# A change to a kernel

A Trainium2 kernel in Tile. Each change is traced through the code before it is run; then its result is given, and at the end why.

## The inputs

From the reference program:

~~~python
D_MODEL = 2048
BATCH = 1
SEQ = 256
DEPTH = 1
MIX_WIDTH = D_MODEL
HEAD_DIM = 128
DSWA_HEADS = (MIX_WIDTH // 2) // HEAD_DIM
DSWA_CONFIGS = ((128, 1), (512, 4), (2048, 16))
ROT_DIM = HEAD_DIM // 4
ROPE_THETA = 500000.0
MLA_HEADS = (MIX_WIDTH // 2) // HEAD_DIM
Q_LORA_RANK = 512
KV_LORA_RANK = 512
QK_NOPE_DIM = 128
QK_ROPE_DIM = 64
V_HEAD_DIM = 128
D_FF = 4 * D_MODEL
Q_BLOCK = 128
NORM_EPS = 1e-6
NEG_INF = -1e30
A_WIDTH = DSWA_HEADS * HEAD_DIM
IN_SPLITS = (A_WIDTH, 2 * A_WIDTH, 3 * A_WIDTH,
             3 * A_WIDTH + Q_LORA_RANK,
             3 * A_WIDTH + Q_LORA_RANK + KV_LORA_RANK)
IN_COLS = 3 * A_WIDTH + Q_LORA_RANK + KV_LORA_RANK + QK_ROPE_DIM
OUT_ROWS = DSWA_HEADS * HEAD_DIM + MLA_HEADS * V_HEAD_DIM
kernel_name = "hybrid_dilated_swa_mla_sandwich"
_drawn_inputs = setup_inputs
def setup_inputs(seed: int = 0) -> dict:
    key = jax.random.key(seed)
    ks = jax.random.split(key, 16)
    f32 = jnp.float32
    def w(k, shape, fan_in):
        return jax.random.normal(k, shape, f32) * (fan_in ** -0.5)
    def gain(k, n):
        return 1.0 + 0.05 * jax.random.normal(k, (DEPTH, n), f32)
    x = jax.random.normal(ks[0], (BATCH, SEQ, D_MODEL), f32)
    offset = jax.random.randint(ks[1], (BATCH, 1), 0, 2048, dtype=jnp.int32)
    positions = offset + jnp.arange(SEQ, dtype=jnp.int32)[None, :]
    return {
        "x": x,
        "positions": positions,
        "norm_attn_pre": gain(ks[2], D_MODEL),
        "norm_attn_post": gain(ks[3], D_MODEL),
        "w_in": w(ks[4], (DEPTH, D_MODEL, IN_COLS), D_MODEL),
        "q_latent_norm": gain(ks[5], Q_LORA_RANK),
        "kv_latent_norm": gain(ks[6], KV_LORA_RANK),
        "w_uq": w(ks[7], (DEPTH, Q_LORA_RANK, MLA_HEADS * (QK_NOPE_DIM + QK_ROPE_DIM)), Q_LORA_RANK),
        "w_ukv": w(ks[8], (DEPTH, KV_LORA_RANK, MLA_HEADS * (QK_NOPE_DIM + V_HEAD_DIM)), KV_LORA_RANK),
        "w_out": w(ks[9], (DEPTH, OUT_ROWS, D_MODEL), OUT_ROWS),
        "norm_mlp_pre": gain(ks[10], D_MODEL),
        "norm_mlp_post": gain(ks[11], D_MODEL),
        "w_up": w(ks[12], (DEPTH, D_MODEL, D_FF), D_MODEL),
        "w_down": w(ks[13], (DEPTH, D_FF, D_MODEL), D_FF),
    }
def setup_inputs(seed=0):
    import zlib
    import numpy as np
    out = dict(_drawn_inputs(seed))
    spreads = {}
    factors = {}
    for name, (base, spread) in spreads.items():
        noise = np.random.default_rng([zlib.crc32(name.encode()), seed]).standard_normal(out[name].shape)
        drawn = base * np.exp(spread * noise) if base else spread * noise
        out[name] = __import__('jax').numpy.asarray(drawn.astype(out[name].dtype))
    for name, factor in factors.items():
        out[name] = (out[name] * factor).astype(out[name].dtype)
    return out
~~~

## The kernel

This version passes the check below. Parts that the changes do not touch are left out, as marked.

~~~python
import numpy as np
import concourse.bass as bass
import concourse.tile as tile
from concourse import mybir
from concourse.masks import make_identity
F32 = mybir.dt.float32
F32R = mybir.dt.float32r
I32 = mybir.dt.int32
BF16 = mybir.dt.bfloat16
AF = mybir.ActivationFunctionType
OP = mybir.AluOpType
PSUM = bass.MemoryType.PSUM
P = 128
D = 2048
S = 256
NB = S // P
KD = D // P
HA = 8
HB = 8
NOPE = 128
RB = 64
RA = 32
QR = 512
KVR = 512
FF = 4 * D
EPS = 1e-6
THETA = 500000.0
CONFIGS = ((128, 1), (512, 4), (2048, 16))
NEG = -1e30
SCALE_A = 128.0 ** -0.5
SCALE_B = float((NOPE + RB)) ** -0.5
CW = 1024
MAGIC = 1.5 * 2.0 ** 23
PI_LO = 3.1415925
# ... lines 35 to 52 left out
RAW_BUFS, W_BUFS, W_AHEAD, AHEAD_NORM = 5, 8, 6, 4
APART = (5, 7)
FINE = 6
X_PIECES = ((2, 1, 1), (3, 2, 2), (5, 4, 3), (8, 7, 3), (11, 10, 3), (14, 13, 3))
N_WARM = 8
B_ORDER = ("k0", "k1", "q0", "k2", "q1", "k3", "q2", "q3")
OUT_PIECES = ((0, 0, 512), (1, 0, 512), (2, 0, 512), (3, 0, 256), (3, 256, 256))
DA = (3.0, 0.5, 3.0, 3.0, 4.0, 3.0, 0.5)
DB = (2.5, 0.5, 2.0, 3.0, 3.0, 2.0)
D_PAIR, D_KR = 3.5, 10.0
D_X0, D_X, D_SS, D_TAB = 8.0, 3.0, 3.0, (14.0, 20.0)
D_NORM, D_HT, D_SECOND = 4.5, 1.5, 4.0
UP_STEP = 2.4
D_BACK, D_TURN, D_NEG, D_LO, D_ADD = 12.0, 8.0, 9.0, 2.0, 26.0
SUMS_AHEAD = 2
UP_PAIRS = [(), *[("ab", "ab2", "ab"), ("ab2", "ab", "ab2")] * 2, ("ab", "ab2", "ab"), ("ab2", "ab", "raw"),
            ("ab", "raw", "raw")]
def up_steps(first, *groups):
    steps = [("k", k) for k in first]
    for i, ks in enumerate(groups):
        steps += [("w", i)] + [("k", k) for k in ks]
    return steps
THREE = up_steps(range(6, 11), (11, 12), (13,), (14, 15))
UP_STEPS = [up_steps(range(16))] + [THREE] * 7
ST = 10 * 256
N_SEVEN = [sum(w == "w" for w, _ in steps) for steps in UP_STEPS]
DOWN_SEVEN = ((7, 9, 11, 13, 15, 19, 21, 23, 27, 29), range(3, 28, 2))
AWAY = range(3, 12, 2)
LATE = 10
SHARED = [k for k in DOWN_SEVEN[0] if k in DOWN_SEVEN[1]]
GT = FF // 512
DOWN_STEPS = [[s for kp in range(2 * GT)
               for s in ([("w", kp)] if kp in ws else [("k", 2 * kp), ("k", 2 * kp + 1)])] for ws in DOWN_SEVEN]
MM = 512 / 2400 + 0.0025
TR = 0.109
class Flow:
    def __init__(self):
        self.clock = 0.0
        self.chains = []
    def start(self, gen, delay=0.0):
        c = [self.clock + delay, gen]
        self.chains.append(c)
        return c
    def spend(self, us):
        self.clock += us
    def pump(self):
        while self.chains:
            c = min(self.chains, key=lambda c: c[0])
            if c[0] > self.clock:
                return
            self._step(c)
    def _step(self, c):
        try:
            c[0] = self.clock + next(c[1])
        except StopIteration:
            self.chains.remove(c)
    def until(self, reached):
        while not reached():
            c = min(self.chains, key=lambda c: c[0])
            self.clock = max(self.clock, c[0])
            self._step(c)
    def finish(self, *chains):
        self.until(lambda: not any(c in self.chains for c in chains))
class Weights:
    def __init__(self, nc, pool, split, bufs, ahead):
        self.nc, self.pool, self.split_fn = nc, pool, split
        self.bufs, self.limit, self.ahead = bufs, bufs, ahead
        self.specs, self.tiles, self.done = [], [], []
        self.first, self.after = {}, {}
    def plan(self, *spec):
        self.specs.append(spec)
        self.done.append(False)
        return len(self.specs) - 1
    def load(self, src, w, name):
        raw = self.pool.tile([P, CW], F32, tag="raw", bufs=RAW_BUFS, name=name)
        out = raw[:, :w]
        if len(src.shape) == 3:
            out = out.rearrange("p (k n) -> p k n", k=src.shape[1])
        self.nc.sync.dma_start(out=out, in_=src)
        return raw
    def emit(self, upto):
        upto = min(upto, self.done.index(False) + self.limit, len(self.specs))
        while len(self.tiles) < upto:
            i = len(self.tiles)
            spec = self.specs[i]
            make = len(spec) == 1
            for f in self.first.pop(i, ()):
                f()
            if not make:
                src, nk, n, g = (*spec, None)[:4]
                w = nk * n
                raw = self.load(src if len(src.shape) == 3 else src.rearrange("(k p) n -> p k n", p=P), w, f"raw{i}")
                for f in self.after.pop(i, ()):
                    f()
            hi = self.pool.tile([P, CW], F32R, tag="hi", bufs=self.bufs, name=f"hi{i}")
            lo = self.pool.tile([P, CW], F32R, tag="lo", bufs=self.bufs, name=f"lo{i}")
            if make:
                spec[0](hi, lo)
                self.tiles.append((hi, lo))
                continue
            def v(t):
                return t[:, :w].rearrange("p (k n) -> p k n", k=nk)
            cuts = [(o, min(o + 512, w)) for o in range(0, w, 512)] if i < FINE else [(0, w)]
            for o, e in cuts:
                self.split_fn(hi[:, o:e], lo[:, o:e], raw[:, o:e], g)
            self.tiles.append((v(hi), v(lo)))
    def get(self, i):
        self.emit(i + 1 + self.ahead)
        return self.tiles[i]
    def free(self, i):
        self.done[i] = True
class Chunk:
    def __init__(self, weights, src, c0, n, kpts, cuts=None, plan=True):
        self.n, self.cuts = n, cuts or [(0, n)]
        self.weights, self.src, self.c0, self.kpts = weights, src, c0, kpts
        self.tiles = []
        self.nk = sum(kpts)
        if plan:
            self.plan(len(kpts))
    def plan(self, n):
        for kp in self.kpts[len(self.tiles):len(self.tiles) + n]:
            k = sum(self.kpts[:len(self.tiles)])
            src = self.src[k * P:(k + kp) * P, self.c0:self.c0 + self.n]
            self.tiles.append((self.weights.plan(src, kp, self.n), k, kp))
class TwoChunk(Chunk):
    def __init__(self, weights, src, c0s):
        self.n, self.cuts, self.nk, self.tiles = 1024, [(0, 512), (512, 512)], KD, []
        two = src[:, c0s[0]:c0s[0] + 2048].rearrange("r (c n) -> r c n", c=2)[:, :, :512]
        for k in range(KD):
            rows = two[k * P:(k + 1) * P]
            if k == 0:
                self.split = [weights.plan(rows[:, c, :], 1, 512) for c in range(2)]
                self.tiles.append((self.split, k, 1))
            else:
                self.tiles.append((weights.plan(rows, 1, 1024), k, 1))
def layer(nc, tc, io):
    flow = Flow()
    def pool(name, side, **kw):
        return tc.alloc_tile_pool(name=name, bufs=1, side=side, **kw)
    con = pool("con", "left")
    spare_con = con.tile([P, 32], F32, name="spare_con")
    wp = pool("wp", "left")
    ps = tc.alloc_tile_pool(name="ps", bufs=1, space=PSUM)
    dram = tc.alloc_tile_pool(name="dram", bufs=1, space=bass.MemoryType.DRAM)
    turn = {}
    def bank(i, name):
        return ps.tile([P, 512], F32, tag=f"bank{i}", bufs=1, name=name)
    def next_bank(first, n, name):
        k = turn[first] = turn.get(first, -1) + 1
        return bank(first + k % n, name)
    def acc_bank(name):
        return next_bank(0, 4, name)
    def tp_bank(name):
        return next_bank(4, 2, name)
    def at_bank(name):
        return next_bank(6, 2, name)
    def mm(out, a, b, start, stop, cost=MM):
        nc.tensor.matmul(out, a, b, start=start, stop=stop)
        flow.spend(cost)
    def transpose(out, a):
        nc.tensor.transpose(out, a, ident)
        flow.spend(TR)
    def split(hi, lo, src, g=None):
        if g is not None:
            return split_gain(hi, lo, src, g)
        nc.scalar.activation(hi, src, AF.Copy)
        nc.vector.tensor_tensor(out=lo, in0=src, in1=hi.bitcast(F32), op=OP.subtract)
    def split_gain(hi, lo, src, g):
        nc.scalar.activation(hi, src, AF.Copy, scale=g)
        nc.vector.scalar_tensor_tensor(
            out=lo, in0=src, scalar=g, in1=hi.bitcast(F32), op0=OP.mult, op1=OP.subtract)
    def tok(t, k, b):
        return t[:, k, b * P:(b + 1) * P]
    weights = Weights(nc, wp, split, W_BUFS, W_AHEAD)
    gcol = con.tile([P, 8 + KD], F32, name="gcol")
    w_in, K2 = io["w_in"], [2] * (KD // 2)
    ch_a = {}
    for half in range(2):
        if not half:
            ch_a[0, "qk"] = TwoChunk(weights, w_in, (0, 1024))
        for i, nm in enumerate("qkv"):
            if half or nm == "v":
                ch_a[half, nm] = Chunk(weights, w_in, i * 1024 + half * 512, 512, K2)
    ch_ckv = Chunk(weights, w_in, 3 * 1024 + QR, KVR + RB, [1] * KD, [(0, 288), (288, 288)])
    ch_cq = Chunk(weights, w_in, 3 * 1024, QR, K2)
    ch_b = []
    for what in B_ORDER:
        pr = int(what[1])
        if what[0] == "k":
            ch_b.append((what, Chunk(weights, io["w_ukv"], pr * 512, 512, [2, 2])))
        else:
            ch_b.append((what, Chunk(weights, io["w_uq"], pr * 384, 384, [2, 2])))
    ch_o = [Chunk(weights, io["w_out"], n * 512, 512, K2, plan=False) for n in range(4)]
    for n, m in ((0, 6), (1, 6), (0, 2), (1, 2), (2, 8), (3, 8)):
        ch_o[n].plan(m)
    def up_weight(j, k):
        return io["w_up"][k * P:(k + 1) * P, j * CW:(j + 1) * CW]
    late = {}
    def seven(load, targets):
        st, tt, H = {}, nc.vector.tensor_tensor, 512
        def fetch():
            ab = st["ab"] = load()
            st["a"], st["b"] = [ab[:, :CW], ab[:, CW:]] if not isinstance(ab, list) else ab
        def sums():
            ab, a, b = st["ab"], st["a"], st["b"]
            t, u = st["t"], st["u"] = targets()
            if not isinstance(ab, list):
                two = [x.rearrange("p (k n) -> p k n", n=H) for x in (t, ab)]
                tt(out=two[0], in0=two[1][:, 0:2, :], in1=two[1][:, 1:4:2, :], op=OP.add)
            else:
                for x, o in ((a, 0), (b, H)):
                    tt(out=t[:, o:o + H], in0=a[:, o:o + H], in1=x[:, H:], op=OP.add)
            tt(out=u[:, :H], in0=t[:, :H], in1=b[:, H:], op=OP.add)
            tt(out=u[:, H:], in0=u[:, :H], in1=b[:, :H], op=OP.add)
        def b11(hi, lo):
            split(hi[:, :H], lo[:, :H], st["a"][:, :H])
        return (fetch, sums), [b11] + [lambda hi, lo, n=n: split(hi, lo, st[n]) for n in "but"]
    def load_two(raw, queue, src):
        queue.dma_start(out=raw.rearrange("p (k n) -> p k n", k=2), in_=src.rearrange("(k p) n -> p k n", p=P))
        return raw
    def seven_up(j, kp):
        def load():
            if UP_PAIRS[j][kp] == "raw":
                return [weights.load(up_weight(j, 2 * kp + i), CW, f"raw_w{j}_{kp}{i}") for i in range(2)]
            return load_two(late[UP_PAIRS[j][kp]], nc.gpsimd if (j, kp) > (1, 0) else nc.sync,
                            io["w_up"][2 * kp * P:(2 * kp + 2) * P, j * CW:(j + 1) * CW])
        return seven(load, lambda: [late["up"].tile([P, CW], F32, tag="T", bufs=2, name=f"{n}{j}_{kp}") for n in "tu"])
    def down_sums(c, kp):
        q = late["st"][:, 2 * CW:2 * CW + 512]
        k = 2 * (kp % 2)
        four_sums(q, uT[kp // 2][:, k:k + 2, :].rearrange("p k s -> p (k s)"))
        left[c, kp] = q
    def down_parts(c, kp):
        st = dpl["dp"].tile([P, CW], F32R, tag="s", bufs=2, name=f"s{c}_{kp}")
        return st, [[st[:, w * 512 + i * P:w * 512 + (i + 1) * P] for w in range(2)] for i in range(4)]
    def down_split(c, kp):
        q = left[c, kp]
        st, left[c, kp] = down_parts(c, kp)
        split(st[:, :512], st[:, 512:], q)
        skeep[kp] = st
    def down_back(c, kp):
        st, left[c, kp] = down_parts(c, kp)
        nc.gpsimd.dma_start(out=st.bitcast(F32), in_=skeep[kp])
    def plan_seven(fetch_sums, fs, after, more=(), late_sums=0, last=()):
        at = max(len(weights.specs) - SUMS_AHEAD, after)
        fetch, sums = fetch_sums
        for n, f in (*more, (0, fetch), (-late_sums, sums), *((0, f) for f in last)):
            weights.first.setdefault(at - n, []).append(f)
        return [weights.plan(f) for f in fs], len(weights.specs)
    wide_u, after = [], 0
    for j in range(FF // CW):
        wide_u.append([])
        for what, k in UP_STEPS[j]:
            if what == "k":
                ts = [weights.plan(up_weight(j, k), 1, CW, *([gcol[:, 8 + k:9 + k]] if j < 2 or k >= 2 * max(N_SEVEN) else []))]
            else:
                ts, after = plan_seven(*seven_up(j, k), after, (), SUMS_AHEAD + 1 if not k and N_SEVEN[j - 1] else 0)
            wide_u[j].append((what, k, ts))
    def down_weight(c, k):
        return io["w_down"][k * P:(k + 1) * P, c * CW:(c + 1) * CW]
    def seven_down(c, kp):
        def load():
            n = DOWN_SEVEN[c].index(kp)
            raw = dpl["ab"]
            if n % 2:
                raw = late["u01" if c else "c"]
            return load_two(raw, nc.gpsimd if c or n > 1 else nc.sync, io["w_down"][2 * kp * P:(2 * kp + 2) * P, c * CW:(c + 1) * CW])
        return seven(load, lambda: [late["st"][:, i * CW:(i + 1) * CW] for i in range(2)])
    dpl, left, skeep, wide_d = {}, {}, {}, []
    for c in range(2):
        wide_d.append([])
        for what, k in DOWN_STEPS[c]:
            if what == "k":
                ts = [weights.plan(down_weight(c, k), 1, CW)]
            else:
                q, parts_q, back = [lambda c=c, k=k, f=f: f(c, k) for f in (down_sums, down_split, down_back)]
                more = {"last": (back,)} if c and k in SHARED else {"more": ((2, q), (1, parts_q))}
                ts, after = plan_seven(*seven_down(c, k), after, **more)
            wide_d[c].append((what, k, ts))
    def in_order(n, apart=(0, 0)):
        f, l = apart[0], n - apart[1]
        return ([(t, b) for b in range(NB) for t in range(f)] + [(t, b) for t in range(f, l) for b in range(NB)]
                + [(t, b) for b in range(NB) for t in range(l, n)])
    def proj(aT, chs, name, order=None, need=None, bank_of=None):
        accs = [[[(bank_of or acc_bank)(f"acc_{name}_{c}_{b}_{i}") for i in range(len(ch.cuts))] for b in range(NB)]
                for c, ch in enumerate(chs)]
        order = order or [(0, t, b) for t, b in in_order(len(chs[0].tiles))]
        left = {(c, b): len(ch.tiles) for c, ch in enumerate(chs) for b in range(NB)}
        uses = {}
        for c, t, b in order:
            ch = chs[c]
            i, k0, kp = ch.tiles[t]
            ws = [weights.get(x) for x in (i if isinstance(i, list) else [i])]
            i = i if isinstance(i, list) else [i]
            if need:
                need(k0 + kp - 1, b)
            if i[0] < FINE:
                hl = [(0, 0), (1, 0)], [(0, 1)]
            else:
                hl = [(0, 0), (0, 1), (1, 0)],
            for g, passes in enumerate(hl):
                for kk in range(kp):
                    k = k0 + kk
                    for j, (o, m) in enumerate(ch.cuts):
                        wt, o = (ws[j], 0) if len(ws) > 1 else (ws[0], o)
                        for p, (x, w) in enumerate(passes):
                            mm(accs[c][b][j][:, :m], tok(aT[x], k, b), wt[w][:, kk, o:o + m],
                               k == 0 and g == 0 and p == 0,
                               k == ch.nk - 1 and g == len(hl) - 1 and p == len(passes) - 1, MM * m / 512)
                    flow.pump()
            left[c, b] -= 1
            for x in i:
                uses[x] = uses.get(x, 0) + 1
                if uses[x] == NB:
                    weights.free(x)
            if not left[c, b]:
                yield c, b, accs[c][b]
    def rstd_of(ss, n, width, name, by=None):
        t = con.tile([P, n], F32, tag="rs_t", bufs=2, name=f"t_{name}")
        r = con.tile([P, n], F32, name=f"rstd_{name}")
        s, e = by or (1.0 / width, EPS)
        nc.vector.tensor_scalar(t, ss, s, e, op0=OP.mult, op1=OP.add)
        nc.gpsimd.tensor_tensor(out=r, in0=t, in1=neg_half.to_broadcast([P, n]), op=OP.pow)
        return r
    mix = pool("mix", "right")
    pa = pool("pa", "right")
    mixT = [mix.tile([P, HA + HB, S], F32R, name=f"mixT_{w}") for w in ("hi", "lo")]
    mix.tile([P, 64], F32, name="mix_pad")
    xT = [pa.tile([P, KD, S], F32R, name=f"xT_{w}") for w in ("hi", "lo")]
    pa.tile([P, 104], F32, name="pa_pad")
    neg_half = con.tile([P, 1], F32, name="neg_half")
    nc.gpsimd.memset(neg_half, -0.5)
    ident = con.tile([P, P], F32, name="ident")
    make_identity(nc, ident)
    warm = con.tile([P, 1], F32, name="warm")
    if N_WARM:
        zero = mix.tile([P, 512], BF16, name="zero")
        nc.vector.memset(zero, 0.0)
        wb = tp_bank("warm")
        for _ in range(N_WARM):
            nc.tensor.matmul(wb, zero[:, :P], zero, start=True, stop=True)
    def x_load(k0, nk):
        raw = wp.tile([P, CW], F32, tag="raw", bufs=RAW_BUFS, name=f"xraw{k0}")
        v = raw[:, :nk * (S + 1)].rearrange("p (k s) -> p k s", k=nk)
        nc.sync.dma_start(out=v, in_=io["xt"][k0 * P:(k0 + nk) * P, :].rearrange("(k p) s -> p k s", p=P))
        return v
    def x_piece(k0, nk):
        v = x_load(k0, nk)
        for kk in range(nk):
            k = k0 + kk
            split_gain(xT[0][:, k, :], xT[1][:, k, :], v[:, kk, :S], v[:, kk, S:S + 1])
    for i, k0, nk in X_PIECES:
        weights.first[i] = [lambda k0=k0, nk=nk: x_piece(k0, nk)]
    nc.scalar.activation(warm, neg_half, AF.Copy)
    x0 = x_load(0, 1)[:, 0]
    def x_first():
        nc.vector.tensor_scalar_mul(xT[0][:, 0, :], x0[:, :S], x0[:, S:])
        nc.vector.scalar_tensor_tensor(out=xT[1][:, 0, :], in0=x0[:, :S], scalar=x0[:, S:],
                                       in1=xT[0][:, 0, :].bitcast(F32), op0=OP.mult, op1=OP.subtract)
    weights.after[0] = [x_first]
    weights.emit(2)
    xs = [mix.tile([P, D], F32, name=f"x{b}") for b in range(NB)]
    cst = mix.tile([P, 704], F32, name="cst")
    freq, bias_a, bias_b = cst[:, 0:192], cst[:, 192:448], cst[:, 448:704]
    pos_i = con.tile([P, NB], I32, name="pos_i")
    trig = mix.tile([P, 2, NB, 96], F32, name="trig")
    ss0 = con.tile([P, NB], F32, name="ss0")
    ss0h = con.tile([P, NB, 2], F32, name="ss0h")
    rstd0 = []
    def prelude():
        yield D_X0
        nc.scalar.dma_start(out=gcol, in_=io["gains"])
        for pc in range(4):
            for b in range(NB):
                c = slice(pc * 512, (pc + 1) * 512)
                nc.sync.dma_start(out=xs[b][:, c], in_=io["x"][b * P:(b + 1) * P, c])
                yield D_X
        yield D_SS
        for b in range(NB):
            for pc in range(2):
                c = slice(pc * 1024, (pc + 1) * 1024)
                junk = pa.tile([P, 1024], BF16, tag="v", name=f"junk0_{b}{pc}")
                nc.scalar.activation(junk, xs[b][:, c], AF.Square, accum_out=ss0h[:, b, pc:pc + 1])
                yield 1.5
        nc.vector.reduce_sum(ss0, ss0h, axis=mybir.AxisListType.X)
        rstd0.append(rstd_of(ss0, NB, D, "pre"))
    def tables():
        yield D_TAB[0]
        nc.scalar.dma_start(out=pos_i, in_=io["pos"])
        nc.scalar.dma_start(out=cst, in_=io["consts"])
        yield D_TAB[1]
        pos_f = con.tile([P, NB], F32, name="pos_f")
        nc.vector.tensor_copy(pos_f, pos_i)
        ang = pa.tile([P, 2, NB, 96], F32, tag="qkT", bufs=2, name="ang")
        kk_ = pa.tile([P, 2, NB, 96], F32, tag="qkT", bufs=2, name="kk_")
        for w in range(2):
            for b in range(NB):
                nc.vector.tensor_scalar_mul(ang[:, w, b, :], freq[:, w * 96:(w + 1) * 96], pos_f[:, b:b + 1])
            nc.vector.tensor_scalar(kk_[:, w], ang[:, w], 1.0 / (2 * np.pi), 0.25 * w, op0=OP.mult, op1=OP.add)
        yield 1.0
        nc.vector.tensor_scalar(kk_, kk_, MAGIC, -MAGIC, op0=OP.add, op1=OP.add)
        for c in (C1, C2, C3):
            nc.vector.scalar_tensor_tensor(out=ang, in0=kk_, scalar=-c, in1=ang, op0=OP.mult, op1=OP.add)
        yield 1.0
        nc.vector.tensor_scalar_add(ang[:, 1], ang[:, 1], float(np.pi / 2))
        nc.vector.tensor_scalar(ang, ang, PI_LO, -PI_LO, op0=OP.min, op1=OP.max)
        yield 4.0
        nc.scalar.activation(trig, ang, AF.Sin)
    def rope(tmp_pool, dst, src, half, nh, first, name):
        w = 2 * half
        def table(i, lo, hi):
            return trig[:, i, :, first + lo:first + hi].unsqueeze(2).to_broadcast([P, NB, nh, hi - lo])
        t1 = tmp_pool.tile([P, NB, nh, w], F32, tag="rp1", bufs=1, name=f"rp1_{name}")
        t2 = tmp_pool.tile([P, NB, nh, w], F32, tag="rp2", bufs=1, name=f"rp2_{name}")
        nc.vector.tensor_tensor(out=t1, in0=src, in1=table(1, 0, w), op=OP.mult)
        nc.vector.tensor_tensor(out=t2[:, :, :, :half], in0=src[:, :, :, half:], in1=table(0, 0, half), op=OP.mult)
        nc.vector.tensor_tensor(out=t2[:, :, :, half:], in0=src[:, :, :, :half], in1=table(0, half, w), op=OP.mult)
        nc.vector.tensor_tensor(out=dst, in0=t1, in1=t2, op=OP.add)
    def softmax_pv(wk, dl, sc, bias, scale, v, head, name):
        s = wk.tile([P, 384], F32, tag="s", bufs=2, name=f"s_{name}")
        st = wk.tile([P, 8], F32, tag="st", bufs=3, name=f"st_{name}")
        spans = ((0, 128, bias[:, 128:256]), (128, 384, bias))
        for i, (a, e, m) in enumerate(spans):
            nc.vector.tensor_tensor_reduce(
                out=s[:, a:e], in0=sc[:, a:e], in1=m, op0=OP.add, op1=OP.max, scale=1.0,
                scalar=-3e38, accum_out=st[:, i:i + 1])
        nc.vector.tensor_scalar_mul(st[:, 2:4], st[:, 0:2], -scale)
        yield dl[2]
        for i, (a, e, m) in enumerate(spans):
            nc.scalar.activation(s[:, a:e], s[:, a:e], AF.Exp, bias=st[:, 2 + i:3 + i], scale=scale,
                                 accum_out=st[:, 4 + i:5 + i])
        yield dl[3]
        nc.vector.reciprocal(st[:, 6:8], st[:, 4:6])
        for i, (a, e, m) in enumerate(spans):
            nc.vector.tensor_scalar_mul(s[:, a:e], s[:, a:e], st[:, 6 + i:7 + i])
        yield dl[4]
        tp = tp_bank(f"pT_{name}")
        for c in range(3):
            transpose(tp[:, c * P:(c + 1) * P], s[:, c * P:(c + 1) * P])
        pT = wk.tile([P, 384], F32, tag="pT", bufs=2, name=f"pT_{name}")
        nc.scalar.activation(pT, tp[:, :384], AF.Copy)
        yield dl[5]
        o = at_bank(f"o_{name}")
        mm(o[:, :S], v[0], pT[:, :S], True, False, 2 * MM)
        mm(o[:, P:S], v[1], pT[:, S:384], False, True, MM)
        split(mixT[0][:, head, :], mixT[1][:, head, :], o[:, :S])
    def heads_a(qkv, half, hs, after):
        while any(c in flow.chains for c in after):
            yield 0.5
        for h in hs:
            nm = f"a{half}{h}"
            tp = tp_bank(f"qkT_{nm}")
            for i, w in enumerate("qk"):
                for b in range(NB):
                    transpose(tp[:, (2 * i + b) * P:(2 * i + b + 1) * P], qkv[w][:, b, h * 128:(h + 1) * 128])
            qkT = pa.tile([P, 512], F32, tag="qkT", bufs=2, name=f"qkT_{nm}")
            nc.vector.tensor_copy(qkT, tp)
            yield DA[0]
            sc = at_bank(f"sc_{nm}")
            mm(sc[:, 0:128], qkT[:, 0:128], qkT[:, 256:384], True, True, MM)
            mm(sc[:, 128:384], qkT[:, 128:256], qkT[:, 256:512], True, True, 2 * MM)
            yield DA[1]
            yield from softmax_pv(pa, DA, sc, bias_a, SCALE_A,
                                  [qkv["v"][:, b, h * 128:(h + 1) * 128] for b in range(NB)], half * 4 + h, nm)
            yield DA[6]
    def evac_a(t, accs, nm, half):
        while pre in flow.chains:
            yield 0.5
        for b in range(NB):
            nc.scalar.activation(t[:, b, :], accs[b][0], AF.Copy, scale=rstd0[0][:, b:b + 1])
        yield 1.0
        while tab in flow.chains:
            yield 0.5
        if nm != "v":
            tv = t.rearrange("p b (h d) -> p b h d", d=128)[:, :, :, :RA]
            rope(pa, tv, tv, RA // 2, 4, 0, f"{nm}{half}")
    pre = flow.start(prelude())
    tab = flow.start(tables())
    heads, evacs = [], []
    for half in range(2):
        qkv = {}
        for nms in (("qk", "v") if not half else "qkv"):
            accs = [acc for _, _, acc in proj(xT, [ch_a[half, nms]], f"{nms}{half}",
                                              bank_of=at_bank if (half, nms) == (0, "v") else None)]
            for i, nm in enumerate(nms):
                t = pa.tile([P, NB, 512], F32, tag=nm, name=f"{nm}_{half}")
                qkv[nm] = t
                evacs.append(flow.start(evac_a(t, [[acc[i]] for acc in accs], nm, half)))
            flow.pump()
        flow.finish(*heads)
        heads = [flow.start(heads_a(qkv, half, hs, evacs), 2.0 + d) for hs, d in (((0, 1), 0.0), ((2, 3), D_PAIR))]
    lat = pool("lat", "left")
    ckv = lat.tile([P, NB, KVR + RB], F32, name="ckv")
    cq = lat.tile([P, NB, QR], F32, name="cq")
    ss1 = con.tile([P, 2, NB], F32, name="ss1")
    rstd1 = {}
    latT = {"kv": [t[:, HA + 4:, :] for t in mixT]}
    def latent(c, i, n, pl):
        for b in range(NB):
            junk = pl.tile([P, 512], BF16, tag="junk", bufs=1, name=f"junk_{n}{b}")
            nc.scalar.activation(junk, c[:, b, :512], AF.Square, accum_out=ss1[:, i, b:b + 1])
        rstd1[n] = rstd_of(ss1[:, i, :], NB, 512, n)
        cT = latT[n]
        for k2 in range(2):
            t = tp_bank(f"c{n}t_{k2}")
            for kk in range(2):
                k = 2 * k2 + kk
                for b in range(NB):
                    transpose(t[:, kk * S + b * P:kk * S + (b + 1) * P], c[:, b, k * P:(k + 1) * P])
            for kk in range(2):
                k = 2 * k2 + kk
                g = (4 if n == "kv" else 0) + k
                split_gain(cT[0][:, k, :], cT[1][:, k, :], t[:, kk * S:(kk + 1) * S], gcol[:, g:g + 1])
            yield 1.0
    for _, b, acc in proj(xT, [ch_ckv], "ckv"):
        for i in range(2):
            nc.scalar.activation(ckv[:, b, i * 288:(i + 1) * 288], acc[i][:, :288], AF.Copy, scale=rstd0[0][:, b:b + 1])
    kv_chain = flow.start(latent(ckv, 0, "kv", lat), 2.0)
    for _, b, acc in proj(xT, [ch_cq], "cq"):
        nc.scalar.activation(cq[:, b, :], acc[0], AF.Copy, scale=rstd0[0][:, b:b + 1])
    flow.finish(kv_chain, *heads)
    pa.release()
    pb = pool("pb", "right")
    krT = pb.tile([P, 2, S], F32, name="krT")
    def shared_key():
        kr = pb.tile([P, NB, 2, RB], F32, name="kr")
        for j in range(2):
            rope(pb, kr[:, :, j:j + 1, :], ckv[:, :, 512:576].unsqueeze(2), RB // 2, 1, 32, f"kr{j}")
        nc.gpsimd.memset(krT, 0.0)
        yield 3.0
        t = tp_bank("krt")
        for b in range(NB):
            transpose(t[:, b * P:(b + 1) * P], kr[:, b].rearrange("p a d -> p (a d)"))
        for j in range(2):
            nc.vector.tensor_copy(krT[j * 64:(j + 1) * 64, j, :], t[j * 64:(j + 1) * 64, :S])
    latT["q"] = [pb.tile([P, 4, S], F32R, name=f"cqT_{w}") for w in ("hi", "lo")]
    pb.tile([P, 104], F32, name="pb_pad")
    q_chain = flow.start(latent(cq, 1, "q", pb), 2.0)
    kr_chain = flow.start(shared_key(), D_KR)
    kT = pb.tile([P, HB, S], F32, name="kT")
    vB = pb.tile([P, NB, HB, 128], F32, name="vB")
    def keys(pr, kb):
        t = tp_bank(f"kt{pr}")
        for h in range(2):
            for b in range(NB):
                transpose(t[:, h * S + b * P:h * S + (b + 1) * P], kb[:, b, h, :])
        nc.vector.tensor_copy(kT[:, 2 * pr:2 * pr + 2, :], t.rearrange("p (h s) -> p h s", h=2))
        yield 0
    def pair_b(pr, qb, after):
        qv = qb.rearrange("p b (h d) -> p b h d", d=192)
        qr = pb.tile([P, NB, 2, RB], F32, tag="qr", bufs=1, name=f"qr{pr}")
        rope(pb, qr, qv[:, :, :, 128:192], RB // 2, 2, 32, f"qr{pr}")
        yield 1.0
        t = tp_bank(f"qt{pr}")
        for h in range(2):
            for b in range(NB):
                transpose(t[:, h * S + b * P:h * S + (b + 1) * P], qv[:, b, h, :128])
        qT = pb.tile([P, 2, S], F32, tag="qT", bufs=2, name=f"qT{pr}")
        nc.vector.tensor_copy(qT, t.rearrange("p (h s) -> p h s", h=2))
        yield 1.5
        t = tp_bank(f"qrt{pr}")
        for b in range(NB):
            transpose(t[:, b * P:(b + 1) * P], qr[:, b].rearrange("p a d -> p (a d)"))
        qrT = pb.tile([P, S], F32, tag="qrT", bufs=2, name=f"qrT{pr}")
# ... lines 617 to 621 left out
        def head(j):
            h = 2 * pr + j
            sc = at_bank(f"sc_b{h}")
            for o, b in ((0, 0), (128, 1)):
                n = (b + 1) * P
                qs = slice(b * P, (b + 1) * P)
                mm(sc[:, o:o + n], qT[:, j, qs], kT[:, h, :n], True, False, (b + 1) * MM)
                mm(sc[:, o:o + n], qrT[:, qs], krT[:, j, :n], False, True, (b + 1) * MM)
            yield DB[1]
            yield from softmax_pv(pb, DB, sc, bias_b, SCALE_B, [vB[:, b, h, :] for b in range(NB)], HA + h, f"b{h}")
        second = flow.start(head(1), D_PAIR)
        yield from head(0)
# ... lines 634 to 636 left out
    for what, ch in ch_b:
        pr = int(what[1])
        if what[0] == "k":
            kb = pb.tile([P, NB, 2, 128], F32, tag="kb", bufs=1, name=f"kb{pr}")
            for _, b, acc in proj(latT["kv"], [ch], f"ukv{pr}"):
                av = acc[0].rearrange("p (h w d) -> p h w d", h=2, w=2)
                nc.scalar.activation(kb[:, b], av[:, :, 0, :], AF.Copy, scale=rstd1["kv"][:, b:b + 1])
                nc.scalar.activation(vB[:, b, 2 * pr:2 * pr + 2, :], av[:, :, 1, :], AF.Copy, scale=rstd1["kv"][:, b:b + 1])
            k_chain[pr] = flow.start(keys(pr, kb), 2.0)
        else:
            flow.finish(q_chain)
            qb = pb.tile([P, NB, 384], F32, tag="qb", bufs=2, name=f"qb{pr}")
            for _, b, acc in proj(latT["q"], [ch], f"uq{pr}"):
                nc.scalar.activation(qb[:, b, :], acc[0][:, :384], AF.Copy, scale=rstd1["q"][:, b:b + 1])
            after = [kr_chain, k_chain[pr]] + ([pair_chain[pr - 1]] if pr else [])
            pair_chain[pr] = flow.start(pair_b(pr, qb, after), 2.0)
    ssy = [con.tile([P, 4], F32, name=f"ssy{b}") for b in range(NB)]
    ssx = [con.tile([P, 4], F32, name=f"ssx{b}") for b in range(NB)]
    gg4, gg = con.tile([P, 4], F32, name="gg4"), con.tile([P, 1], F32, name="gg")
    ssr = [con.tile([P, 2], F32, name=f"ssr{b}") for b in range(NB)]
    rstd2 = [None] * NB
    parts = [0] * NB
    def out_evac(n, b, a):
        po, yg, g_post = late["po"], late["yg"], late["g_post"]
        c = slice(n * 512, (n + 1) * 512)
        junk = po.tile([P, 512], BF16, tag="junk", bufs=1, name=f"junko{n}{b}")
        nc.scalar.activation(junk, a, AF.Square, accum_out=ssy[b][:, n:n + 1])
        nc.vector.tensor_tensor(out=yg[b][:, c], in0=a, in1=g_post[:, c], op=OP.mult)
    pw, pwi = [con.tile([P, NB], F32, name=n) for n in ("pw", "pwi")]
    pws = con.tile([P, 4, NB], F32, name="pws")
    pwk, pwn = dram.tile([P, NB], F32, name="pwk"), spare_con[:, :NB]
    xkeep = [dram.tile([P, D], F32, name=f"xkeep{b}") for b in range(NB)]
    def by_quarter(rows):
        return rows.rearrange("(t q) d -> q t d", q=4)
    def powers():
        po, g_post = late["po"], late["g_post"]
        yield 8.0
        for n in range(4):
            junk = po.tile([P, 512], BF16, tag="junk", bufs=1, name=f"junkg{n}")
# ... lines 676 to 683 left out
        nc.vector.tensor_scalar_mul(pwi, pwi, 0.5)
        nc.gpsimd.dma_start(out=pwk, in_=pwi)
        for i, (v, c) in enumerate(((pwi, 1.0 / D), (pwi, EPS), (pw, EPS))):
            nc.vector.scalar_tensor_tensor(out=pws[:, i, :], in0=v, scalar=c, in1=v, op0=OP.mult, op1=OP.mult)
        for q in range(4):
            nc.gpsimd.dma_start(out=pwn[32 * q:32 * q + 32], in_=by_quarter(pwk)[q])
        for b in range(NB):
            for c in (slice(0, CW), slice(CW, D)):
                nc.vector.tensor_scalar_mul(xs[b][:, c], xs[b][:, c], pw[:, b:b + 1])
                yield 1.5
    def residual(b):
# ... lines 695 to 697 left out
        def update(ns):
            cs = [slice(n * 512, (n + 1) * 512) for n in ns]
            for c in cs:
                nc.vector.scalar_tensor_tensor(out=xs[b][:, c], in0=yg[b][:, c], scalar=r, in1=xs[b][:, c],
                                               op0=OP.mult, op1=OP.add)
        update((0, 1))
        yield D_NORM
        for n in range(4):
            t = tp_bank(f"ht{n}{b}")
            for k in range(4):
                transpose(t[:, k * P:(k + 1) * P], xs[b][:, n * 512 + k * P:n * 512 + (k + 1) * P])
            tv = t.rearrange("p (k s) -> p k s", k=4)
            if n in (0, 1):
                update((n + 2,))
            split(hT[0][:, 4 * n:4 * n + 4, b * P:(b + 1) * P], hT[1][:, 4 * n:4 * n + 4, b * P:(b + 1) * P], tv)
            parts[b] += 1
            yield D_HT
        nc.sync.dma_start(out=xkeep[b], in_=xs[b])
        for n in range(4):
            c = slice(n * 512, (n + 1) * 512)
            junk = po.tile([P, 512], BF16, tag="junk", bufs=1, name=f"junkx{n}{b}")
# ... lines 719 to 724 left out
    def heads_done(k, b):
        if k >= HA:
            flow.finish(pair_chain[(k - HA) // 2])
    def h_done(k, b):
        flow.until(lambda: 4 * parts[b] > k)
    res = [None] * NB
    for ns in ((0, 1), (2,), (3,)):
        if len(ns) == 2:
            order = [(c, t, b) for ts in (range(6), range(6, 8)) for c in range(2) for t in ts for b in range(NB)]
        else:
            order = [(0, t, b) for t, b in in_order(8, (0, APART[0] if ns == (3,) else 0))]
        for c, b, acc in proj(mixT, [ch_o[n] for n in ns], f"o{ns[0]}", order, heads_done):
            n = ns[c]
            if not late:
# ... lines 739 to 742 left out
                late["hT"] = [hp.tile([P, KD, S], F32R, name=f"hT_{w}") for w in ("hi", "lo")]
                po = late["po"] = pool("po", "right")
                late["g_post"] = po.tile([P, D], F32, name="g_post")
                nc.sync.dma_start(out=late["g_post"],
                                  in_=io["norm_attn_post"].partition_broadcast(P).rearrange("p o d -> p (o d)"))
                late["yg"] = [po.tile([P, D], F32, name=f"yg{b}") for b in range(NB)]
# ... lines 749 to 757 left out
    def u_tile(j):
        if j not in uT:
            if j in (0, 1, 10, 11, 12, 13):
                t2 = late["u01" if j < 2 else "ab2" if j < 12 else "ab"][:, j % 2 * CW:(j % 2 + 1) * CW]
            else:
                tag = {"tag": "T", "bufs": 2} if j > 13 else {"tag": f"uT{j}", "bufs": 1}
                t2 = late["up"].tile([P, CW], F32, name=f"uT{j}", **tag)
            uT[j] = t2.rearrange("p (k s) -> p k s", k=4)
        return uT[j]
    def up_evac(j, b, acc, order):
        yield UP_STEP * order
        if j < GT - 2:
            r = late["up"].tile([P, 512], F32, tag="r", bufs=3, name=f"r{j}_{b}")
        else:
            r = u_tile(j)[:, 2 * b:2 * b + 2, :].rearrange("p k s -> p (k s)")
        nc.scalar.activation(r, acc, AF.Relu, scale=rstd2[b])
        nc.scalar.activation(r, r, AF.Square)
        keep = dram.tile([P, 512], F32, name=f"rkeep{j}_{b}")
        nc.scalar.dma_start(out=keep.rearrange("(a t) (q c) -> (t q) a c", a=4, q=4),
                            in_=r.rearrange("m (a c) -> m a c", a=4))
        flow.start(turn_u(j, b, keep), D_BACK + (8.0 if (j, b) == (GT - 1, NB - 1) else 0.0))
    turned = set()
    def turn_u(j, b, keep):
# ... lines 781 to 783 left out
        else:
            x = late["up"].tile([P, 512], F32, tag="r", bufs=3, name=f"x{j}_{b}")
        nc.scalar.dma_start(out=x, in_=keep)
        yield D_TURN
        nc.vector.transpose(u_tile(j)[:, :, b * P:(b + 1) * P].rearrange("p k (q t) -> p k q t", q=4),
# ... lines 789 to 793 left out
    def lo_away(g):
        ukeep[g] = dram.tile([P, CW], F32, name=f"ukeep{g}")
        u = uT[g].rearrange("p k s -> p (k s)")
        for h in range(2):
            c = slice(h * 512, (h + 1) * 512)
            t = late["up"].tile([P, 512], F32, tag="r", bufs=3, name=f"neg{g}_{h}")
            nc.scalar.activation(t.bitcast(F32R), u[:, c], AF.Copy, scale=-1.0)
            yield 1.0
            nc.scalar.dma_start(out=ukeep[g][:, c], in_=t)
# ... lines 803 to 809 left out
        for h in range(2):
            c = slice(h * 512, (h + 1) * 512)
            nc.gpsimd.dma_start(out=ukeep[g][:, c], in_=u[:, c], accum_op=OP.add)
            yield 2.0 if g < LATE else 10.0
    def split_u(c, g):
        flow.until(lambda: g in turned)
        if (c, g) == (0, 0):
            uh, ul = [wp.tile([P, CW], F32R, tag=w, bufs=W_BUFS, name=f"u{w}0").rearrange("p (k s) -> p k s", k=4)
                      for w in ("hi", "lo")]
        else:
            uh = dpl["dp"].tile([P, 4, S], F32R, tag="uhi", bufs=2, name=f"uhi{c}_{g}")
            ul = u_lo.pop((c, g), None) or lo_tile(c, g)
        u, h, l = [x.rearrange("p k s -> p (k s)") for x in (uT[g], uh, ul)]
        if c and g or g in AWAY:
            nc.scalar.activation(h, u, AF.Copy)
            if not c:
                load_lo(c, g, ul)
# ... lines 827 to 830 left out
    def lo_tile(c, g):
        if c and g > 3 and g % 4 in (0, 3):
            return late["up"].tile([P, 4, S], F32R, tag="uT4" if g % 4 else "uT2", bufs=1, name=f"ulo{c}_{g}")
        return dpl["dp"].tile([P, 4, S], F32R, tag="ulo", bufs=2, name=f"ulo{c}_{g}")
    def load_lo(c, g, ul=None):
        if ul is None:
            ul = u_lo[c, g] = lo_tile(c, g)
        nc.gpsimd.dma_start(out=ul.rearrange("p k s -> p (k s)").bitcast(F32), in_=ukeep[g])
    def keep_u(g):
        ukeep[g] = dram.tile([P, CW], F32, name=f"ukeep{g}")
        nc.sync.dma_start(out=ukeep[g], in_=us[0, g][1].rearrange("p k s -> p (k s)").bitcast(F32))
    def keep_s(kp):
        st, skeep[kp] = skeep[kp], dram.tile([P, CW], F32, name=f"skeep{kp}")
        nc.sync.dma_start(out=skeep[kp], in_=st.bitcast(F32))
    def four_sums(q, f):
        tt = nc.vector.tensor_tensor
        fs, qs = [x.rearrange("p (k s) -> p k s", s=P) for x in (f, q)]
        tt(out=qs[:, 0:2], in0=fs[:, 0:2], in1=fs[:, 1:4:2], op=OP.subtract)
        tt(out=qs[:, 2], in0=qs[:, 0], in1=fs[:, 3], op=OP.add)
        tt(out=qs[:, 3], in0=fs[:, 2], in1=qs[:, 2], op=OP.subtract)
    sums = []
    def left_sums(kp):
# ... lines 853 to 858 left out
        fs, qs = [x.rearrange("p (k s) -> p k s", s=P) for x in (f, q)]
        keep = kp >= min(N_SEVEN[1:])
        n = 512 if keep else 384
        tt(out=qs[:, 0], in0=fs[:, 0], in1=fs[:, 1], op=OP.subtract)
        tt(out=qs[:, 3] if keep else fs[:, 1], in0=fs[:, 1], in1=fs[:, 3], op=OP.subtract)
        tt(out=qs[:, 1], in0=qs[:, 0], in1=fs[:, 3], op=OP.add)
        tt(out=qs[:, 2], in0=fs[:, 2], in1=qs[:, 1], op=OP.subtract)
        st = [late["st"][:, 768 * kp + i * n:768 * kp + (i + 1) * n] for i in range(2)]
        yield 3.0
        for t, x in ((hs, f), (st, q[:, :n])):
            nc.scalar.activation(t[0], x, AF.Copy)
        yield 1.5
        for t, x in ((hs, f), (st, q[:, :n])):
            tt(out=t[1], in0=x, in1=t[0].bitcast(F32), op=OP.subtract)
        s3, s2, s4, *s1 = [[t[:, i * P:(i + 1) * P] for t in st] for i in range(n // P)]
        sums.append((s3, s1[0] if keep else [t[:, P:S] for t in hs], s2, s4))
        yield 0.5
    def all_sums():
        for kp in range(2):
            yield from left_sums(kp)
        yield 8.0
        yield from left_sums(2)
    def three(out, a, w, first, last):
        for i, (x, y) in enumerate(((0, 0), (0, 1), (1, 0))):
            mm(out, a[x], w[y], first and i == 0, last and i == 2)
    def seven_products(ts, left, accs, m, first, last, m_first=False):
        (a11, a12, a22), (s3, s1, s2, s4) = left
        prods = ((a11, 0, 0, 1), (a12, 1, 0, (0, 0)), (s4, 1, 1, (0, 1)), (s2, 2, 0, 6), (a22, 2, 1, (1, 0)),
# ... lines 887 to 889 left out
        for p, (a, i, half, to) in enumerate(prods):
# ... lines 891 to 897 left out
    def close(c, m):
        tt = nc.vector.tensor_tensor
        nc.scalar.activation(c[0], m[1], AF.Copy)
        for out, x, y, op in ((1, m[6], c[0], OP.subtract), (2, m[7], c[1], OP.subtract),
                              (3, m[5], c[2], OP.subtract), (1, m[5], c[1], OP.add)):
            tt(out=c[out], in0=x, in1=y, op=op)
        return dict(zip(PARTS, c))
    def closing():
        return [late["c"][:, i * 512:(i + 1) * 512] for i in range(4)]
    PARTS = ((0, 0), (0, 1), (1, 0), (1, 1))
    evac = []
    for j in range(FF // CW):
        at = {bn: 4 * (j % 2) + i for i, bn in enumerate(PARTS)}
# ... lines 911 to 918 left out
        for t, b in order:
            what, k, tiles = steps[t]
            if (j, t, b) == (0, 8, 0):
# ... lines 922 to 925 left out
                late["st"] = late["up"].tile([P, ST], F32R, tag="st", bufs=1, name="st")
                for n in ("ab", "ab2", "c", "u01"):
                    late[n] = late["up"].tile([P, 2 * CW], F32, name=n)
# ... lines 929 to 968 left out
    ssd = [con.tile([P, 4], F32, name=f"ssd{b}") for b in range(NB)]
    def down_mm(c, u, k, b, n, w, first, last):
        three(y[b][2 * c + n], [tok(u[x], k % 4, b) for x in range(2)], [t[:, 0, n * 512:n * 512 + 512] for t in w],
              first, last)
    def spare(i, n):
        return uT[i + n // 2].rearrange("p k s -> p (k s)")[:, (n % 2) * 512:(n % 2) * 512 + 512]
    def square(n, b, of=None):
        junk = dpl["dp"].tile([P, 512], BF16, tag="junk", bufs=1, name=f"junkd{n}{b}")
        nc.scalar.activation(junk, y[b][n] if of is None else of, AF.Square, accum_out=ssd[b][:, n:n + 1])
    def gain(n, b):
        yg[n, b] = spare(2 * b, n)
        nc.vector.tensor_tensor(out=yg[n, b], in0=y[b][n], in1=spare(4, n), op=OP.mult)
    def final(b):
        part = con.tile([P, 2], F32, name=f"part{b}")
# ... lines 983 to 985 left out
        t = con.tile([P, 1], F32, tag="rs_f", bufs=2, name=f"t_fin{b}")
        r = con.tile([P, 1], F32, name=f"rstd_fin{b}")
# ... lines 988 to 1011 left out
    def load_gain(n, out):
        nc.sync.dma_start(out=out, in_=io["norm_mlp_post"][:, n * 512:(n + 1) * 512]
                          .partition_broadcast(P).rearrange("p o d -> p (o d)"))
    def half_evac(more, g_half):
        order = [(b, n) for n in range(2) for b in range(NB)]
        for b, n in order:
            yg[n, b] = more[b, n]
            nc.vector.tensor_tensor(out=yg[n, b], in0=y[b][n], in1=yg[n, b], op=OP.add)
        added[0] = True
        yield 20.0
        for b, n in order:
            square(n, b, yg[n, b])
            yield 4.0
            nc.vector.tensor_tensor(out=yg[n, b], in0=yg[n, b], in1=g_half[n], op=OP.mult)
            yield 1.0
    added = [False]
    def three_more(out, a, w):
        for x, z in ((0, 0), (0, 1), (1, 0)):
            nc.tensor.matmul(out, a[x], w[z], start=False, stop=(x, z) == (1, 0), skip_group_check=True)
            flow.spend(MM)
    hp.release()
    dp = dpl["dp"] = pool("dp", "left")
    late["st"] = up.tile([P, ST], F32, tag="st", bufs=1, name="st_down")
    dpl["ab"] = dp.tile([P, 2 * CW], F32, name="ab_down")
    us, loaded = {(0, 0): u_next}, [0]
    for c in range(2):
        for i, (b, n) in enumerate(PARTS):
            y[b][2 * c + n] = bank(4 * c + i, f"y{b}{2 * c + n}")
        accs = {(b, n): y[b][2 * c + n] for b, n in PARTS}
        ws = DOWN_SEVEN[c]
        for t, (what, k, tiles) in enumerate(wide_d[c]):
# ... lines 1043 to 1075 left out
            if (c, what, k) == (0, "k", 36):
                g_half = [late["up"].tile([P, 512], F32, tag="r", bufs=3, name=f"g_half{n}") for n in range(2)]
# ... lines 1078 to 1130 left out
def build(nc, arrays):
    io = {n: nc.dram_tensor(f"in_{n}", a.shape, mybir.dt.from_np(a.dtype), kind="ExternalInput").ap()
          for n, a in arrays.items()}
    io["out"] = nc.dram_tensor("out_0", (S, D), F32, kind="ExternalOutput").ap()
    with tile.TileContext(nc) as tc, tc.manual_schedule():
        layer(nc, tc, io)
def kernel(**inputs):
    import concourse.bacc as bacc
    from concourse.bass_utils import run_bass_kernel_spmd
    nc = bacc.Bacc("TRN2", target_bir_lowering=False, num_devices=1)
    arrays = arrays_of({n: np.asarray(v) for n, v in inputs.items()})
    build(nc, arrays)
    r = run_bass_kernel_spmd(nc, [{f"in_{n}": a for n, a in arrays.items()}], core_ids=[0])
    return r.results[0]["out_0"].reshape(1, S, D)
~~~

## The check

Each version is built for the chip and then run in the instruction-level simulator with its race detector on. The run must end, and the outputs must be finite and agree with the reference within bounds. A version can fail by a data race, a semaphore race, a deadlock, NaN or inf, wrong values, a read of memory that it has not written, or a refusal by the build. The simulator fills memory that was never written with NaN and refuses most reads of bytes that still belong to an earlier tile. Tile gives a tile its slot at its first write; tiles of one tag take their slots in the order in which the code first writes them, while other ready work may be reordered; a deadlock over slots is found when the kernel is built.

## Change 1, to the kernel above

~~~diff
--- before.py
+++ after.py
@@ -443,8 +443,8 @@
         yield D_TAB[1]
         pos_f = con.tile([P, NB], F32, name="pos_f")
         nc.vector.tensor_copy(pos_f, pos_i)
-        ang = pa.tile([P, 2, NB, 96], F32, tag="qkT", bufs=2, name="ang")
-        kk_ = pa.tile([P, 2, NB, 96], F32, tag="qkT", bufs=2, name="kk_")
+        ang = pa.tile([P, 2, NB, 96], F32, tag="s", bufs=2, name="ang")
+        kk_ = pa.tile([P, 2, NB, 96], F32, tag="s", bufs=2, name="kk_")
         for w in range(2):
             for b in range(NB):
                 nc.vector.tensor_scalar_mul(ang[:, w, b, :], freq[:, w * 96:(w + 1) * 96], pos_f[:, b:b + 1])
@@ -496,21 +496,17 @@
         mm(o[:, :S], v[0], pT[:, :S], True, False, 2 * MM)
         mm(o[:, P:S], v[1], pT[:, S:384], False, True, MM)
         split(mixT[0][:, head, :], mixT[1][:, head, :], o[:, :S])
+    scored = []
     def heads_a(qkv, half, hs, after):
         while any(c in flow.chains for c in after):
             yield 0.5
         for h in hs:
             nm = f"a{half}{h}"
-            tp = tp_bank(f"qkT_{nm}")
-            for i, w in enumerate("qk"):
-                for b in range(NB):
-                    transpose(tp[:, (2 * i + b) * P:(2 * i + b + 1) * P], qkv[w][:, b, h * 128:(h + 1) * 128])
-            qkT = pa.tile([P, 512], F32, tag="qkT", bufs=2, name=f"qkT_{nm}")
-            nc.vector.tensor_copy(qkT, tp)
-            yield DA[0]
+            qT, kT = [qkv[w][:, :2, h * P:(h + 1) * P] for w in "qk"]
             sc = at_bank(f"sc_{nm}")
-            mm(sc[:, 0:128], qkT[:, 0:128], qkT[:, 256:384], True, True, MM)
-            mm(sc[:, 128:384], qkT[:, 128:256], qkT[:, 256:512], True, True, 2 * MM)
+            scored.append(nm)
+            mm(sc[:, 0:128], qT[:, 0], kT[:, 0], True, True, MM)
+            mm(sc[:, 128:384], qT[:, 1], kT, True, True, 2 * MM)
             yield DA[1]
             yield from softmax_pv(pa, DA, sc, bias_a, SCALE_A,
                                   [qkv["v"][:, b, h * 128:(h + 1) * 128] for b in range(NB)], half * 4 + h, nm)
@@ -519,13 +515,30 @@
         while pre in flow.chains:
             yield 0.5
         for b in range(NB):
-            nc.scalar.activation(t[:, b, :], accs[b][0], AF.Copy, scale=rstd0[0][:, b:b + 1])
+            out, a = t[:, b + (nm != "v"), :], accs[b][0]
+            if nm != "v":
+                out, a = [v.rearrange(f"p ({o}) -> p a h c", a=4, h=4) for v, o in ((out, "a h c"), (a, "h a c"))]
+            nc.scalar.activation(out, a, AF.Copy, scale=rstd0[0][:, b:b + 1])
         yield 1.0
         while tab in flow.chains:
             yield 0.5
-        if nm != "v":
-            tv = t.rearrange("p b (h d) -> p b h d", d=128)[:, :, :, :RA]
-            rope(pa, tv, tv, RA // 2, 4, 0, f"{nm}{half}")
+        if nm == "v":
+            return
+        tv = t[:, 1:, :128].rearrange("p b (h d) -> p b h d", d=RA)
+        rope(pa, tv, tv, RA // 2, 4, 0, f"{nm}{half}")
+        keeps = [dram.tile([P, 512], F32, name=f"keep{nm}{half}{b}") for b in range(NB)]
+        yield 2.0
+        for b in range(NB):
+            nc.gpsimd.dma_start(out=keeps[b].rearrange("(a t) (q c) -> (t q) a c", a=4, q=4),
+                                in_=t[:, b + 1, :].rearrange("m (a c) -> m a c", a=4))
+        yield 5.0
+        for b in range(NB):
+            nc.gpsimd.dma_start(out=t[:, b + 1, :], in_=keeps[b])
+        yield 8.0
+        for b in range(NB):
+            nc.vector.transpose(t[:, b, :].rearrange("p (h t q) -> p h q t", h=4, q=4),
+                                t[:, b + 1, :].rearrange("p (q h c) -> p h q c", q=4, h=4))
+            yield 1.0
     pre = flow.start(prelude())
     tab = flow.start(tables())
     heads, evacs = [], []
@@ -535,7 +548,8 @@
             accs = [acc for _, _, acc in proj(xT, [ch_a[half, nms]], f"{nms}{half}",
                                               bank_of=at_bank if (half, nms) == (0, "v") else None)]
             for i, nm in enumerate(nms):
-                t = pa.tile([P, NB, 512], F32, tag=nm, name=f"{nm}_{half}")
+                flow.until(lambda: len(scored) == 4 * half)
+                t = pa.tile([P, NB + (nm != "v"), 512], F32, tag=nm, name=f"{nm}_{half}")
                 qkv[nm] = t
                 evacs.append(flow.start(evac_a(t, [[acc[i]] for acc in accs], nm, half)))
             flow.pump()
~~~

### Trace

1. The hunks, in order.
- `ang`, `kk_` ([P,2,2,96] fp32, 1536 B) move from tag `qkT` to tag `s`, bufs=2, in `pa`.
- `scored` is new. `heads_a` loses four PE transposes into `tp_bank`, the `qkT` tile, its DVE copy and `yield DA[0]`; the score matmuls into `at_bank` read `qkv["q"]`, `qkv["k"]` blocks 0 and 1 directly.
- `evac_a`: q/k go to blocks 1 and 2 of `t` in a permuted layout; rope runs on `t[:, 1:, :128]`; two gpsimd DMAs go out to DRAM tiles `keeps`, two come back, then two `nc.vector.transpose` write blocks 0 and 1.
- The main loop gains `flow.until(len(scored) == 4 * half)`; q/k tiles grow to [P,3,512].

2. Tag `s`. `s` in `softmax_pv` is [P,384] fp32, 1536 B, the same size and bufs. `ang` and `kk_` take both slots; their last readers are the `scalar_tensor_tensor` loop and `activation(trig, ang, AF.Sin)`, which need only `cst` and `pos_i`. The first `s` is traced after the evacs end, and those loop on `while tab in flow.chains`, so both slots are free by then.

3. Space. Tag `qkT` had 2 × 2048 B and is now unused: −4096 B. q and k each grow from 4096 to 6144 B: +4096 B. The size of `pa` is unchanged.

4. Evacuation layout. PSUM column h·128 + a·32 + c is read as `p a h c`; the output column is a·128 + h·32 + c. So `t[m, b+1, a*128+h*32+c]` = Q_b[m, h, 32a+c]. Both operands have three free dims (input steps 32, 128, 1; output steps 128, 32, 1). For v, `b + False` = b and the early `return` matches the old skipped rope.

5. Rope. Columns 0..127 are a = 0, that is dims 0..31 of four heads, RA = 32. `tv` has shape [P,2,4,32], as `t1` = [P,NB,nh,w] with nh = 4, w = 32 expects; its b index 0,1 maps to blocks 1,2, token blocks 0,1 of `trig`. The values match the old `[:, :, :, :RA]` view.

6. Store to DRAM. Element (m, a, c) of the source goes to row a·32 + t, column q·128 + c, with m = 4t + q. The merge `(t q)` is one dim, since t steps 512 = 4 × 128. With c = h·32 + c′: `keeps[b][a*32+t, q*128+h*32+c']` = Q_b[4t+q, h, 32a+c′]. Trial: m = 0, a = 0 → row 0, columns 0..127; m = 65, a = 2 → row 80, columns 128..255; m = 127, a = 3 → row 127, columns 384..511. Each element is named once, runs are 512 B, 512 descriptors per DMA, no cast, and the SBUF side takes partitions from dim 0 only.

7. Load back. `t[:, b+1, :]` ← `keeps[b]` reads what the store wrote and overwrites what it read. The Trainium skill, "DMA: Bandwidth & Descriptors", states that a shared queue does not order two DMAs, so is this pair ordered? `keeps[b]` is a `dram.tile` and `t` a `pa.tile`; the store is traced first, so Tile draws the read-after-write on `keeps[b]` and the write-after-read on `t`, each a completion wait.

8. DVE transpose. The Trainium skill, "VectorE: DVE Perf Modes", gives it as 32×32 blocks only, going to SBUF. Input `p h q c`: partition a·32 + t, block (h,q), element c′. Transposed block: partition a·32 + c′, element t, value Q_b[4t+q, h, 32a+c′]. The output view `p (h t q) -> p h q t` places it at column h·128 + 4t + q. Hence `t[d, b, h*128+m]` = Q_b[m,h,d] with d = 32a + c′, the full transpose with its columns in the order of m. Trial: h = 1, m = 65, d = 70: DRAM row 80, column 128 + 32 + 6 = 166; output partition 70, column 193 = 128 + 65. Is a stepped output (t steps 4) legal? The Trainium skill does not say; all steps stay inside the partition row, and the innermost count is 32 on both sides. This stays a small build risk.

9. Overlap of the two transposes. b = 0 reads block 1 and writes block 0; b = 1 reads block 2 and writes block 1. No instruction overlaps itself. The second overwrites the first one's input; it is traced later on the same tile, a write-after-read that Tile tracks. Block 0 is first written here, before any matmul reads it, because `heads_a` loops until every chain in `evacs` has left `flow.chains`.

10. Score matmuls. `qT[:, 0]` is [128 d, 128 tokens of block 0], `kT[:, 0]` likewise: `sc[:, 0:128]` as before. `kT` is [P,2,128] with step 512, flattening to keys 0..255 for `sc[:, 128:384]`, the old `qkT[:, 256:512]`. The second `start=True` clears bits, not data, and columns 0..127 receive no further accumulation. Fp32 SBUF operands remain.

11. The new `until`. Half 0: 0 == 0 at once. Half 1: the four half-0 heads append a00, a02, a01, a03 in some order; half-1 heads start only after the loop, so the count stops at 4 and cannot be skipped. While unmet, head chains exist, so `min` has an argument. It ensures all reads of `q_0`, `k_0` are traced before `q_1`, `k_1` take the single slots.

12. Slot of v, with later heads. `v_1`'s evac starts with delay 0 and `flow.pump()` traces its ACT write at once. Are the reads of `v_0` by the last heads traced by then? After `proj` of q1 the `until` has all four scores traced. The PV matmul follows a score by DA[1..5] = 0.5+3+3+4+3 = 13.5 µs plus pump lag. `proj` of k1 and v1 each spend 16 × 2 × 3 × 0.216 = 20.7 µs and pump at every k. After 41 µs the PV reads precede the write of `v_1` in the trace, so no cycle forms on that slot.

13. PSUM rotation. Banks 0..3 hold q,k of half 0; their ACT evacuation comes before the new yields, so q1 (banks 0,1) and k1 (2,3) follow it as before. `v_1` reuses banks 0,1: q1's evac is pumped right after its start. Banks 6,7 of v0 are read at once, ahead of the first `sc`. The removed `tp_bank` calls shift only the parity of banks 4/5, each traced write-then-read without a yield.

14. Removed waits. The `qkT` slot throttle goes; `s` (bufs=2) and the at-banks are still shared by two chains only. `sc` is written, and after DA[1] = 0.5 read; can two other `at_bank` calls fall in between? Only the other chain could call, and its `o` and next `sc` are DA[6] = 0.5 apart after a step that runs later than this score, so the reader, due earlier, is stepped first.

15. Neighbours. The new DMAs share the Pool queue with `rstd_of`'s pow; their waits depend on rope and earlier DMAs, all traced before. `junk0` under tag `v` ends with `pre`. `flow.finish(*heads)` for half 1 happens before `pa.release()`, covering the evacs through `after`. `arrays_of` is left out and untouched.

16. Weighing. No fault follows from the printed lines: layout, space and slot order close. The riskiest new access is the second DVE transpose overwriting block 1 after the DMA round trip, closed by trace order on tile `t` and by the `after` loop in `heads_a`. The residual risk is a refusal of the stepped transpose output. The version is expected to pass.

Verdict before the run: it passes the check (chance of passing: 80 in 100).

### Result

The version passed the check. It also gave the right result on a Trainium2 chip.

## Why change 1 passed

A near version deadlocked:

~~~text
DeadlockException: Deadlock detected!
Tile raw44_1060 (needed by I-1061, InstDMACopy from kernel.py::131) is waiting for a slot of tag 'raw' of pool 'wp' (bufs=5); all of that tag's slots are held by raw39_910, raw40_964, raw41_986, raw42_1012, raw43_1030.
Tile q_1_905 (needed by I-906, InstActivation from kernel.py::519) is waiting for a slot of tag 'q' of pool 'pa' (bufs=1); all of that tag's slots are held by q_0_524.
Tile sc_a01_937 (needed by I-938, InstMatmult from kernel.py::210) is waiting for a slot of tag 'bank6' of pool 'ps' (bufs=1); all of that tag's slots are held by o_a00_919.
[cut]
~~~

From that version to this one:

~~~diff
--- before.py
+++ after.py
@@ -444,6 +444,6 @@
         pos_f = con.tile([P, NB], F32, name="pos_f")
         nc.vector.tensor_copy(pos_f, pos_i)
-        ang = pa.tile([P, 2, NB, 96], F32, tag="q", name="ang")
-        kk_ = pa.tile([P, 2, NB, 96], F32, tag="k", name="kk_")
+        ang = pa.tile([P, 2, NB, 96], F32, tag="s", bufs=2, name="ang")
+        kk_ = pa.tile([P, 2, NB, 96], F32, tag="s", bufs=2, name="kk_")
         for w in range(2):
             for b in range(NB):
@@ -497,4 +497,5 @@
         mm(o[:, P:S], v[1], pT[:, S:384], False, True, MM)
         split(mixT[0][:, head, :], mixT[1][:, head, :], o[:, :S])
+    scored = []
     def heads_a(qkv, half, hs, after):
         while any(c in flow.chains for c in after):
@@ -504,4 +505,5 @@
             qT, kT = [qkv[w][:, :2, h * P:(h + 1) * P] for w in "qk"]
             sc = at_bank(f"sc_{nm}")
+            scored.append(nm)
             mm(sc[:, 0:128], qT[:, 0], kT[:, 0], True, True, MM)
             mm(sc[:, 128:384], qT[:, 1], kT, True, True, 2 * MM)
@@ -547,4 +549,5 @@
                                               bank_of=at_bank if (half, nms) == (0, "v") else None)]
             for i, nm in enumerate(nms):
+                flow.until(lambda: len(scored) == 4 * half)
                 t = pa.tile([P, NB + (nm != "v"), 512], F32, tag=nm, name=f"{nm}_{half}")
                 qkv[nm] = t
~~~

The weak place is the single slot of tags `q` and `k` (`bufs=1` in `pool`). The DMA round trip adds 2 + 5 + 8 + 1 + 1 = 17 µs of yields to `evac_a`, so the half-0 heads start later. The earlier kernel had no guard there; its shorter evacs likely got the reads of `q_0` traced in time.

The rule is the check's: a tile takes its slot at its first write, so `q_1` waits until every reader of `q_0` is done. `flow.until(lambda: len(scored) == 4 * half)` delays `q_1`'s evac until all four scores are traced; no yield lies between `scored.append(nm)` and the two `mm` calls.

The near version lacks that line. In its message, I-906, the ACT write of `q_1_905`, waits on `q_0_524`. I-938, the score of head a01, reads `q_0` but waits for `bank6`, held by `o_a00_919`. The message is cut; the closing link is likely the ACT Copy in `split(..., o[:, :S])`, traced after I-906. `build` traces the layer under `tc.manual_schedule()`, so each engine issues its instructions in the order written, and that Copy stays behind I-906. The `raw` wait is likely a consequence. The build found that deadlock, so no program reached a chip.

The trace in hindsight. Step 11 decided it: the `until` puts all reads of `q_0`, `k_0` ahead of the slot change. The counts hold: 13.5 µs, 20.7 µs, row 80, columns 166 and 193.

Step 16 ranked the second DVE transpose as riskiest; the near version shows the `q` slot was the live risk. The doubt in step 8 over the stepped transpose output is settled by the build and the chip run. Step 13's "each traced write-then-read without a yield" rested, for the `qrt` bank in `pair_b`, on left-out lines. Step 12 rests on `Flow` delays, not on a guard; other delays are not run.

To carry over. When a change lengthens the chain that fills a `bufs=1` tile, check that every reader of the old tile is traced before the next tile of that tag is first written. Look for an explicit guard, and check whether the waiting write sits on an engine queue ahead of work those readers need.
